# A change to a kernel

A Trainium2 kernel in raw Bass. Each change is traced through the code before it is run; then its result is given, and at the end why.

## The inputs

From the reference program:

~~~python
D_MODEL = 1024
BATCH = 1
SEQ = 256
DEPTH = 2
DEC_BATCH = 8
DEC_SEQ = 1
PAST_LEN = 2048
PAGE_SIZE = 128
MIX_DIM = 2 * D_MODEL
RWKV_DIM = MIX_DIM // 2
RWKV_HEAD = 64
RWKV_HEADS = RWKV_DIM // RWKV_HEAD
DECAY_LORA = 64
AAA_LORA = 64
GATE_LORA = 160
RWKV_PROJ = 3 * RWKV_DIM + DECAY_LORA + AAA_LORA + GATE_LORA
RWKV_GN_EPS = 64e-5
SC_DIM = MIX_DIM // 4
SC_WIDTH = 3
SC_PROJ = 3 * SC_DIM
SSM_DIM = MIX_DIM // 4
SSM_HEADDIM = 64
SSM_HEADS = SSM_DIM // SSM_HEADDIM
SSM_GROUPS = 2
SSM_STATE = 128
SSM_CONV = 4
SSM_CONV_DIM = SSM_DIM + 2 * SSM_GROUPS * SSM_STATE
SSM_PROJ = SSM_DIM + SSM_CONV_DIM + SSM_HEADS
SSD_CHUNK = 128
IN_COLS = RWKV_PROJ + SC_PROJ + SSM_PROJ
D_FF = 2816
NORM_EPS = 1e-6
kernel_name = 'hymba_rwkv7_shortconv_mamba2_macaron_step'
~~~

The reference program's inputs, by name, type and shape:

~~~text
x_prompt: float32 [1, 256, 1024]
x_sample: float32 [8, 1, 1024]
state_rwkv_shift: float32 [2, 8, 3360]
state_rwkv_wkv: float32 [2, 8, 16, 64, 64]
state_sc_buf: float32 [2, 8, 2, 512]
state_ssm_conv: float32 [2, 8, 3, 1024]
state_ssm: float32 [2, 8, 8, 64, 128]
norm_ffn1: float32 [2, 1024]
ffn1_w_in: float32 [2, 1024, 5632]
ffn1_w_out: float32 [2, 2816, 1024]
norm_mix: float32 [2, 1024]
w_in: float32 [2, 1024, 6440]
rwkv_mu: float32 [2, 3360]
rwkv_w0: float32 [2, 1024]
rwkv_w2: float32 [2, 64, 1024]
rwkv_a0: float32 [2, 1024]
rwkv_a2: float32 [2, 64, 1024]
rwkv_g2: float32 [2, 160, 1024]
rwkv_k_k: float32 [2, 1024]
rwkv_k_a: float32 [2, 1024]
rwkv_r_k: float32 [2, 16, 64]
rwkv_ln_w: float32 [2, 1024]
rwkv_ln_b: float32 [2, 1024]
sc_conv_w: float32 [2, 3, 512]
sc_norm: float32 [2, 512]
ssm_conv_w: float32 [2, 4, 1024]
ssm_conv_b: float32 [2, 1024]
ssm_dt_bias: float32 [2, 8]
ssm_A_log: float32 [2, 8]
ssm_D: float32 [2, 8]
ssm_norm: float32 [2, 512]
w_out: float32 [2, 2048, 1024]
norm_ffn2: float32 [2, 1024]
ffn2_w_in: float32 [2, 1024, 5632]
ffn2_w_out: float32 [2, 2816, 1024]
norm_final: float32 [1024]
~~~

## The kernel

This version passes the check below. Parts that the changes do not touch are left out, as marked.

~~~python
from contextlib import ExitStack
import numpy as np
import concourse.bass as bass
from concourse import mybir
F32 = mybir.dt.float32
F32R = mybir.dt.float32r
ALU = mybir.AluOpType
ACT = mybir.ActivationFunctionType
AX = mybir.AxisListType
P = 128
D = 1024
T = 256
NS = 8
N = T + NS
DEPTH = 2
KT = D // P
FF = 2816
FT = FF // P
HS = 64
RT = 8
RWKV_PROJ = 3 * D + 64 + 64 + 160
XT = 27
# ... lines 23 to 27 left out
MT = 2 * KT
# ... lines 29 to 63 left out
    at, where = 0, {}
# ... lines 65 to 73 left out
class Part:
    def __init__(self, program):
        self.program = program
        self.slot = next(program, None)
# ... lines 78 to 83 left out
class Stage:
    def __init__(self, nc, tag):
        self.nc, self.tag, self.ctx, self.sems, self.named = nc, tag, ExitStack(), [], {}
    def __enter__(self):
        return self
    def sem(self, name):
        s = self.ctx.enter_context(self.nc.semaphore(f"{self.tag}_{name}"))
        self.sems.append(s)
        return s
    def s(self, name):
        if name not in self.named:
            self.named[name] = self.sem(name)
        return self.named[name]
    def sb(self, name, shape, dt=F32):
        return self.ctx.enter_context(self.nc.sbuf_tensor(f"{self.tag}_{name}", shape, dt))
    def __exit__(self, *exc):
        if exc[0] is None:
            with self.nc.Block() as block:
                @block.gpsimd
                def _(pool):
                    numbers = sorted(s.num for s in self.sems)
                    starts = [n for n in numbers if n - 1 not in numbers]
                    ends = [n + 1 for n in numbers if n + 1 not in numbers]
                    for first, end in zip(starts, ends):
                        pool.sem_clear(range(first, end))
# ... lines 109 to 116 stand in the diff
            self.lo = [st.sb(f"lo{i}", [P, kp, P], F32R) for i in range(self.RING)]
        else:
            self.raw, self.hi, self.lo = buffers
        self.loaded = [st.sem(f"raw_loaded{i}") for i in range(raw_ring)]
        self.hi_ready = st.sem("hi_ready")
        self.lo_ready = [st.sem("lo_ready_pool"), st.sem("lo_ready_dve")]
        self.used = st.sem("half_used")
        self.on_dve = [n % 2 == 1 if on_dve is None else n in on_dve for n in range(len(halves))]
        self.last, self.landed, total = {}, [], [0] * raw_ring
# ... lines 126 to 150 stand in the diff
    def split_lo(self, eng, n):
        if n >= len(self.halves):
            return
        _, _, w, k = self.halves[n]
        eng.wait_ge(self.hi_ready, n + 1)
        eng.tensor_tensor(self.lo[n % self.RING][:, 0:k, 0:w], self._raw(n),
                          self.hi[n % self.RING][:, 0:k, 0:w].bitcast(F32), ALU.subtract).then_inc(self.lo_ready[self.on_dve[n]], 1)
    def product(self, pe, n, out, x_hi, x_lo, start=True, stop=True, ready=None, part=None):
        _, _, w, k = self.halves[n]
        pe.wait_ge(self.hi_ready, n + 1)
        pe.wait_ge(self.lo_ready[self.on_dve[n]], self.on_dve[:n + 1].count(self.on_dve[n]))
        hi, lo = self.hi[n % self.RING], self.lo[n % self.RING]
        part = range(k) if part is None else part
        for j in part:
            if ready is not None:
                ready(j)
            pe.matmul(out, hi[:, j, 0:w], x_hi[:, j], start=start and j == 0, stop=False)
            pe.matmul(out, hi[:, j, 0:w], x_lo[:, j], start=False, stop=False)
            mm = pe.matmul(out, lo[:, j, 0:w], x_hi[:, j], start=False, stop=stop and j == k - 1)
        if k - 1 in part:
            mm.then_inc(self.used, 1)
class Env:
    def const(self, name):
        at, n = CONST_WHERE[name]
# ... lines 175 to 177 left out
class Norm:
    def __init__(self, st, env, tag, gain, bank, h_hi, h_lo, rs, sq, rt, x_ready=None):
        self.env, self.gain, self.bank, self.x_ready = env, gain, bank, x_ready
        self.h_hi, self.h_lo, self.rs, self.sq, self.rt = h_hi, h_lo, rs, sq, rt
        sem = lambda name: st.sem(f"{tag}_{name}")
        self.hi_done, self.lo_done = sem("h_hi_done"), sem("h_lo_done")
        self.squared, self.folded, self.summed = sem("squared"), sem("squares_folded"), sem("mean_summed")
        self.rooted, self.inverted = sem("rooted"), sem("root_inverted")
    def act_hi(self, act, k):
        if self.x_ready is not None:
            act.wait_ge(self.x_ready, k + 1)
        act.activation(self.h_hi[:, k], self.env.x[:, k], ACT.Copy, scale=self.gain(k)).then_inc(self.hi_done, 1)
    def dve_lo(self, dve, k):
        dve.wait_ge(self.hi_done, k + 1)
        dve.scalar_tensor_tensor(out=self.h_lo[:, k], in0=self.env.x[:, k], scalar=self.gain(k), in1=self.h_hi[:, k].bitcast(F32),
                                 op0=ALU.mult, op1=ALU.subtract).then_inc(self.lo_done, 1)
    def act_square(self, act):
        if self.x_ready is not None:
            act.wait_ge(self.x_ready, KT)
        act.activation(self.sq[:], self.env.x[:], ACT.Square).then_inc(self.squared, 1)
    def dve_fold(self, dve):
        dve.wait_ge(self.squared, 1)
        for i, w in enumerate((4, 2, 1)):
            if i:
                dve.wait_ge(self.folded, i)
            dve.tensor_tensor(self.sq[:, 0:w], self.sq[:, 0:w], self.sq[:, w:2 * w], ALU.add).then_inc(self.folded, 1)
    def pe_mean(self, pe):
        pe.wait_ge(self.folded, 3)
        pe.matmul(self.env.ps[:, self.bank, 0:N], self.env.const("mean"), self.sq[:, 0], start=True, stop=True).then_inc(self.summed, 1)
    def act_root(self, act):
        act.wait_ge(self.summed, 1)
        act.activation(self.rt[:], self.env.ps[:, self.bank, 0:N], ACT.Sqrt, bias=self.env.eps[:, 0:1]).then_inc(self.rooted, 1)
    def dve_invert(self, dve):
        dve.wait_ge(self.rooted, 1)
        dve.reciprocal(self.rs[:], self.rt[:]).then_inc(self.inverted, 1)
    def pe_ready(self, pe):
        def ready(j):
# ... lines 215 to 220 stand in the diff
               ("gate_normed", [P, 2, N], F32), ("out_scaled", [P, 2, N], F32))
def ffn_pieces(w_in, w_out, layer, first_piece):
    wi = w_in[layer].rearrange("(k p) c -> p k c", p=P)
    wo = w_out[layer].rearrange("(k p) c -> p k c", p=P)
    pieces, halves = [], []
    for it in range(FT // 2):
        for part in range(2):
            c0 = part * FF + it * 2 * P
            pieces.append([((KT, 0, 2 * P), wi[:, :, c0:c0 + 2 * P])])
        for off in range(2):
            halves += [(first_piece + 2 * it, off * P, P, KT), (first_piece + 2 * it + 1, off * P, P, KT)]
    for c in range(KT // 2):
        for k0, kn in FFN_PARTS:
            halves += [(first_piece + len(pieces), off * P, P, kn) for off in range(2)]
# ... lines 235 to 243 stand in the diff
            self.buf[name] = place(f"{tag}_{name}", at, shape, dt)
            at += 4 * shape[1] * shape[2]
        sem = lambda name: st.sem(f"{tag}_{name}")
        self.gate_done, self.pr_done = sem("gate_normed_done"), sem("out_scaled_done")
        self.silu_done, self.hid_done = sem("silu_done"), sem("inner_done")
        self.ghi_done, self.glo_done, self.x_added = sem("hid_hi_done"), sem("hid_lo_done"), sem("x_added")
    def pool(self, pool):
        for n in range(self.base, self.base + FFN_OUT):
            if not self.ws.on_dve[n]:
                self.ws.split_lo(pool, n)
    def act(self, act):
        ws, base, buf = self.ws, self.base, self.buf
# ... lines 256 to 261 left out
        def hidden_hi(m):
            act.wait_ge(self.hid_done, m + 1)
            act.activation(g_hi[:, m], hid[:, m % 2], ACT.Copy).then_inc(self.ghi_done, 1)
# ... lines 265 to 280 left out
    def dve(self, dve):
        ws, base, buf, env, rs = self.ws, self.base, self.buf, self.env, self.norm.rs
        sg, hid, gn, pr, g_hi, g_lo = (buf[k] for k in ("silu_gate", "inner", "gate_normed", "out_scaled", "hid_hi", "hid_lo"))
        dve.wait_ge(self.norm.inverted, 1)
        def gate(m):
            dve.wait_ge(ws.used, base + 2 * m + 1)
# ... lines 287 to 296 left out
        def hidden_lo(m):
            dve.wait_ge(self.ghi_done, m + 1)
            dve.tensor_tensor(g_lo[:, m], hid[:, m % 2], g_hi[:, m].bitcast(F32), ALU.subtract).then_inc(self.glo_done, 1)
# ... lines 300 to 308 left out
        for mt in range(KT):
# ... lines 310 to 313 left out
            dve.wait_ge(ws.used, n + 1)
            if mt >= 2:
                dve.wait_ge(self.x_added, mt - 1)
            dve.tensor_tensor(pr[:, mt % 2], env.ps[:, mt % 4, 0:N], rs[:], ALU.mult).then_inc(self.pr_done, 1)
            dve.wait_ge(self.pr_done, mt + 1)
            dve.scalar_tensor_tensor(out=env.x[:, mt], in0=pr[:, mt % 2], scalar=0.5, in1=env.x[:, mt],
                                     op0=ALU.mult, op1=ALU.add).then_inc(self.x_added, 1)
# ... lines 321 to 324 left out
            if self.following is not None and mt % 2 == 0 and mt:
                self.following.dve_lo(dve, mt - 2)
                self.following.dve_lo(dve, mt - 1)
        if self.following is not None:
            self.following.dve_lo(dve, KT - 2)
            self.following.dve_lo(dve, KT - 1)
    def pe(self, pe):
        ws, base, env, norm = self.ws, self.base, self.env, self.norm
        g_hi, g_lo = self.buf["hid_hi"], self.buf["hid_lo"]
        for n in range(FFN_IN):
            m = n // 2
            if m >= 2:
# ... lines 337 to 343 stand in the diff
                self.side.pe(pe)
        for n in range(FFN_IN, FFN_OUT):
            i = n - FFN_IN
            c, part, off = i // 6, i // 2 % 3, i % 2
            mt, (k0, kn) = 2 * c + off, FFN_PARTS[i // 2 % 3]
            if part == 0:
                if mt >= 4:
                    pe.wait_ge(self.x_added, mt - 3)
# ... lines 352 to 357 left out
class Vectors:
    def __init__(self, st, env, layer, d, place, at):
        self.env = env
        sem = lambda name: st.sem(f"vec_{name}")
        self.rows = place("vector_rows", at, [P, 2, P])
        self.shift = place("shift_rows", at + 1024, [NS, XT * P])
        self.scb = place("sc_rows", at + 14848, [2 * NS, SC])
        self.conv = place("conv_rows", at + 16896, [3 * NS, D])
        self.zeroed, self.landed = sem("rows_zeroed"), sem("rows_landed")
        self.turned, self.copied, self.derived, self.a_done = sem("rows_turned"), sem("cols_copied"), sem("cols_derived"), sem("ssm_a_done")
        loads = []
        for which, group in ((0, ROWS_A), (1, ROWS_B)):
            for name, n in group:
                src = d[name][layer]
                row = COL[name] - which * P
                if name in ("rwkv_r_k", "sc_conv_w", "ssm_conv_w"):
                    src = src.rearrange("a b -> (a b)")
                full = n if name != "rwkv_mu" else n - 1
                loads.append((self.rows[row:row + full, which, :], src[0:full * P].rearrange("(r f) -> r f", f=P)))
                if full < n:
                    loads.append((self.rows[row + full:row + n, which, 0:RWKV_PROJ - full * P],
                                  src[full * P:RWKV_PROJ].rearrange("(r f) -> r f", r=1)))
        loads.append((self.shift[:, 0:RWKV_PROJ], d["state_rwkv_shift"][layer]))
        loads.append((self.scb[:], d["state_sc_buf"][layer].rearrange("b j f -> (b j) f")))
        loads.append((self.conv[:], d["state_ssm_conv"][layer].rearrange("b j f -> (b j) f")))
        for i, name in enumerate(("ssm_dt_bias", "ssm_A_log", "ssm_D")):
            loads.append((env.heads[:, i:i + 1], d[name][layer].rearrange("(h o) -> h o", o=1)))
        self.loads = loads
# ... lines 386 to 388 left out
    def sp(self, sp):
        sp.wait_ge(self.zeroed, 2)
        for dst, src in self.loads:
            sp.dma_start(dst, src).then_inc(self.landed, 16)
    def act(self, act):
        act.wait_ge(self.landed, 16 * len(self.loads))
        act.activation(self.env.heads[:, 3:4], self.env.heads[:, 1:2], ACT.Exp).then_inc(self.a_done, 1)
    def pe(self, pe):
        env, ps = self.env, self.env.ps
        ident = env.const("ident")
        nb = sum(n for _, n in ROWS_B)
        pe.wait_ge(self.landed, 16 * len(self.loads))
# ... lines 401 to 410 left out
        mm.then_inc(self.turned, 1)
    def dve(self, dve):
        env, ps = self.env, self.env.ps
        nb = sum(n for _, n in ROWS_B)
        dve.wait_ge(self.turned, 1)
        dve.tensor_copy(env.cols[:, 0:P + nb], ps[:, 4, 0:P + nb]).then_inc(self.copied, 1)
        dve.tensor_copy(env.shift[:], ps[:, 5, 0:XT * NS].rearrange("p (m b) -> p m b", b=NS)).then_inc(self.copied, 1)
        dve.tensor_copy(env.scb[:], ps[:, 4, 256:320].rearrange("p (m j) -> p m j", m=ST)).then_inc(self.copied, 1)
        dve.tensor_copy(env.conv[:], ps[:, 5, 256:448].rearrange("p (m j) -> p m j", m=8)).then_inc(self.copied, 1)
        dve.tensor_copy(env.dcol[:], ps[:, 4, 384:388]).then_inc(self.copied, 1)
        dve.wait_ge(self.copied, 5)
        dve.tensor_scalar(env.omu[:], env.col("rwkv_mu", 0, XT), -1.0, 1.0, ALU.mult, ALU.add).then_inc(self.derived, 1)
        dve.tensor_scalar(env.oka[:], env.col("rwkv_k_a", 0, RT), -1.0, 1.0, ALU.mult, ALU.add).then_inc(self.derived, 1)
        mu = env.col("rwkv_mu", 0, XT).unsqueeze(2).to_broadcast([P, XT, NS])
# ... lines 425 to 428 left out
def load_stage(nc, env, d):
    with Stage(nc, "load") as st:
        xp = st.sb("x_rows", [P, 2, D])
        xs = st.sb("x_sample_rows", [NS, D])
# ... lines 433 to 439 stand in the diff
                sp.dma_start(env.cst[:], d["cst"]).then_inc(cst_in, 16)
                sp.dma_start(xp[:], d["x_prompt"][0].rearrange("(a p) f -> p a f", p=P)).then_inc(rows_in, 16)
# ... lines 442 to 447 stand in the diff
                    pool.memset(env.eps[:, i:i + 1], v).then_inc(eps_set, 1)
            @block.tensor
            def _(pe):
                pe.wait_ge(cst_in, 16)
                pe.wait_ge(gains_in, 32)
                n = (DEPTH + 1) * KT
                pe.transpose(env.ps[:, KT - 1, N:N + n], gains[:], env.const("ident")[0:n, 0:n]).then_inc(gains_turned, 1)
                pe.wait_ge(rows_in, 32)
                for k in range(KT):
                    for a in range(2):
# ... lines 458 to 470 stand in the diff
        gain = env.gains[:, DEPTH * KT:]
        yp, ys = st.sb("y_rows", [P, 2, D]), st.sb("y_sample_rows", [NS, D])
        squared, summed, rooted = st.sem("squared"), st.sem("summed"), st.sem("rooted")
        ready, scaled = st.sem("rs_ready"), st.sem("y_scaled")
        turned, copied, stored = st.sem("y_turned"), st.sem("y_copied"), st.sem("y_stored")
        ps = env.ps
        with nc.Block() as block:
            @block.sync
            def _(sp):
                sp.wait_ge(copied, KT)
                sp.dma_start(d["y_prompt"][0].rearrange("(a p) f -> p a f", p=P), yp[:]).then_inc(stored, 16)
                sp.dma_start(d["y_sample"].rearrange("b a f -> (b a) f"), ys[:]).then_inc(stored, 16)
                sp.wait_ge(stored, 32)
            @block.scalar
            def _(act):
                act.activation(sq[:], env.x[:], ACT.Square).then_inc(squared, 1)
                act.wait_ge(summed, 1)
                act.activation(rt[:], ps[:, 6, 0:N], ACT.Sqrt, bias=env.eps[:, 0:1]).then_inc(rooted, 1)
            @block.tensor
            def _(pe):
                ident = env.const("ident")
                pe.wait_ge(squared, 1)
                for k in range(KT):
                    mm = pe.matmul(ps[:, 6, 0:N], env.const("mean"), sq[:, k], start=k == 0, stop=k == KT - 1)
                mm.then_inc(summed, 1)
                for k in range(KT):
                    pe.wait_ge(scaled, k + 1)
                    if k >= 2:
                        pe.wait_ge(copied, k - 1)
                    b = 3 * (k % 2)
                    for a in range(2):
                        pe.transpose(ps[:, b + a, 0:P], sq[:, k, a * P:(a + 1) * P], ident)
                    pe.transpose(ps[0:NS, b + 2, 0:P], sq[:, k, T:N], ident).then_inc(turned, 1)
            @block.vector
            def _(dve):
                dve.wait_ge(rooted, 1)
                dve.reciprocal(rs[:], rt[:]).then_inc(ready, 1)
                dve.wait_ge(ready, 1)
                for k in range(KT):
                    dve.scalar_tensor_tensor(out=sq[:, k], in0=env.x[:, k], scalar=gain[:, k:k + 1], in1=rs[:],
                                             op0=ALU.mult, op1=ALU.mult).then_inc(scaled, 1)
                for k in range(KT):
                    dve.wait_ge(turned, k + 1)
                    b = 3 * (k % 2)
                    dve.tensor_copy(yp[:, :, k * P:(k + 1) * P], ps[:, b:b + 2, 0:P])
                    dve.tensor_copy(ys[:, k * P:(k + 1) * P], ps[0:NS, b + 2, 0:P]).then_inc(copied, 1)
def conv_prompt(dve, s, dst, src, taps, width, done, first=0):
# ... lines 518 to 538 left out
ZONE = 78688
def front_stage(nc, env, mix, layer, d):
    with Stage(nc, f"front{layer}") as st:
        s, ps, at = st.s, env.ps, mix.place
# ... lines 543 to 545 left out
        A, B, CB, DB, EB = 3, 4, 5, 6, 7
        wi = d["w_in"][layer].rearrange("(k p) c -> p k c", p=P)
        SC0, Z0 = RWKV_PROJ, RWKV_PROJ + SC_PROJ
        X0 = Z0 + 512
        pieces, halves = ffn_pieces(d["ffn1_w_in"], d["ffn1_w_out"], layer, 0)
        base, ffn_count = len(halves), len(pieces)
        halves, tiles = halves + [(ffn_count, 0, 40, KT)], [("tail", 26)]
        pieces.append([((KT, 0, 32), wi[:, :, RWKV_PROJ - 32:RWKV_PROJ]), ((KT, 32, 8), wi[:, :, IN_COLS - 8:IN_COLS])])
        for kind, c0, first, count in (("xbc", X0, 0, 8), ("rwkv", 24 * P, 24, 2), ("z", Z0, 0, 4), ("x", SC0 + 1024, 0, 4),
                                       ("c", SC0 + 512, 0, 4), ("b", SC0, 0, 4), ("rwkv", 8 * P, 8, 8), ("rwkv", 0, 0, 8),
                                       ("rwkv", 16 * P, 16, 8)):
            for i in range(0, count, 2):
                halves += [(len(pieces), off * P, P, KT) for off in range(2)]
# ... lines 559 to 565 stand in the diff
        dt, dv, da = at("dt", 4096, [8, N]), at("dt_abs", 5152, [8, N]), at("dt_a", 6208, [8, N])
        cum, one_row = at("cum", 7264, [8, T]), at("one_row", 8320, [8, T])
        ctmp = at("c_gate", 9376, [P, 2, N])
# ... lines 569 to 584 left out
        sq, ym, acc, ctap = xa[:, 4:8], mix.ys[:, 4:8], mix.ys[:, 0:4], scn
# ... lines 586 to 588 left out
        nrm = at("kk_norm", 20736, [P, RT, N])
        fac, rk = at("key_factor", 63104, [P, 2, N]), at("r_k", 65216, [P, 2, N])
        lnb = at("ln_bias", 67328, [P, 1])
# ... lines 592 to 602 stand in the diff
        hs_in = d["state_ssm"][layer].rearrange("b (m h) p n -> m (h p) b n", h=2)
        hs_out = d["s_ssm"][layer].rearrange("b (m h) p n -> m (h p) b n", h=2)
        with nc.Block() as block:
            @block.sync
            def _(sp):
                def side(sp):
                    yield 4
                    sp.wait_ge(ffn.x_added, KT)
                    for m in range(4):
                        sp.dma_start(hst[:, m], hs_in[m]).then_inc(s("state_in"), 16)
                    yield 31
                    for m in range(2):
                        sp.wait_ge(s("hst_done"), m + 1)
                        sp.dma_start(hs_out[m], hst[:, m]).then_inc(s("state_out"), 16)
                    sp.wait_ge(s("xde_done"), 2)
                    sp.wait_ge(s("hfin_ps"), 1)
                    sp.dma_start(wa2[0:64, :], d["rwkv_w2"][layer]).then_inc(s("lora_in"), 16)
                    sp.dma_start(wa2[64:P, :], d["rwkv_a2"][layer]).then_inc(s("lora_in"), 16)
                    sp.dma_start(g2[:], d["rwkv_g2"][layer][0:P]).then_inc(s("lora_in"), 16)
                    sp.dma_start(g2b[:], d["rwkv_g2"][layer][P:160]).then_inc(s("lora_in"), 16)
                    yield 35
# ... lines 624 to 634 stand in the diff
                sp.wait_ge(s("state_out"), 64)
                sp.wait_ge(s("hfin_stored"), 16)
                sp.wait_ge(s("rows_stored"), 64)
            @block.gpsimd
            def _(pool):
                vec.pool(pool)
                pool.memset(prev[:, :, 0:1], 0.0).then_inc(zeroed, 1)
                pool.memset(mix.xs[:, XT - 1], 0.0).then_inc(zeroed, 1)
                pool.memset(last[:, XT - 1], 0.0).then_inc(zeroed, 1)
                ffn.pool(pool)
                ws.split_lo(pool, base)
                ws.split_lo(pool, base + 2)
                pool.wait_ge(ffn.x_added, KT)
# ... lines 648 to 650 left out
                def side(pool):
# ... lines 652 to 677 left out
            def _(act):
# ... lines 679 to 692 left out
                def side(act):
# ... lines 694 to 743 left out
                    for m in range(4):
# ... lines 745 to 749 left out
                        for b in range(NS):
                            act.activation(outer[:, b], ps[:, B + b // 4, (b % 4) * P:(b % 4 + 1) * P], ACT.Copy,
                                           scale=xs_dt[:, m, b:b + 1]).then_inc(s("outer_in"), 1)
# ... lines 753 to 767 left out
                    act.activation(sc_rows[:], ps[0:18, A, :], ACT.Copy).then_inc(s("rows_done"), 1)
                    for a in range(2):
                        act.activation(cv_rows[:, a * 512:(a + 1) * 512], ps[0:27, DB + a, :], ACT.Copy).then_inc(s("rows_done"), 1)
# ... lines 771 to 780 left out
                    for p in range(RT):
                        yield 40 + p
                        if p == 4:
# ... lines 784 to 786 left out
                            act.activation(nrm[:], nrm[:], ACT.Ln, scale=LN_SCALE).then_inc(s("norm_ln"), 1)
# ... lines 788 to 790 left out
                            act.activation(nrm[:], nrm[:], ACT.Exp, scale=-0.5, bias=lnb[:, 0:1]).then_inc(s("norm_inv"), 1)
                            act.activation(sc_root[:], sc_root[:], ACT.Exp, scale=-0.5).then_inc(s("norm_inv"), 1)
                            act.activation(root[:], root[:], ACT.Exp, scale=-0.5).then_inc(s("norm_inv"), 1)
                        gates(p)
                    yield 48
                    act.wait_ge(s("cum_sum"), RT)
                    act.wait_ge(s("lora_ps"), 3 * RT)
# ... lines 798 to 805 stand in the diff
                ws.split_hi(act, 2)
                ws.split_hi(act, 3)
                norm1.act_root(act)
                ffn.act(act)
                norm2.act_square(act)
                norm2.act_root(act)
                act.wait_ge(zeroed, 6)
                more = Part(side(act))
                for n, (kind, m) in enumerate(tiles):
                    more.go(n)
                    ws.split_hi(act, base + n + 4)
                    if kind in ("rwkv", "tail"):
                        q, w = order.index(m), P if kind == "rwkv" else 32
                        act.wait_ge(evicted, n + 1)
                        act.activation(mix.xs[0:w, m], prev[0:w, q % 2, 1:1 + N], ACT.Copy,
                                       scale=env.omu[0:w, m:m + 1]).then_inc(kept, 1)
                        act.activation(last[0:w, m], prev[0:w, q % 2, T:T + 9], ACT.Copy).then_inc(last_in, 1)
                more.finish()
            @block.vector
            def _(dve):
# ... lines 826 to 837 left out
                def evict(n, kind, m):
                    bank = ps[:, n % 3, 0:N]
                    dve.wait_ge(ws.used, base + n + 1)
# ... lines 841 to 872 left out
                def side(dve):
# ... lines 874 to 909 left out
                    for j in range(4):
                        yield 14 + 2 * j
                        for h in (2 * j, 2 * j + 1):
                            c0 = (h % 2) * T
# ... lines 914 to 1026 left out
                    for slot in range(40, 52):
# ... lines 1028 to 1047 left out
                        if slot == 47:
                            normed_keys(1)
                        if slot == 48:
# ... lines 1051 to 1054 left out
                        if slot == 49:
                            minus_b(1)
                        if slot == 50:
# ... lines 1058 to 1068 stand in the diff
                norm2.dve_fold(dve)
                norm2.dve_invert(dve)
                dve.wait_ge(norm2.inverted, 1)
                dve.wait_ge(zeroed, 6)
                dve.wait_ge(vec.derived, 4)
                more = Part(side(dve))
# ... lines 1075 to 1089 left out
            def _(pe):
# ... lines 1091 to 1096 left out
                def side(pe):
# ... lines 1098 to 1197 left out
                    for slot in range(39, 51):
                        yield slot
                        if slot < 47:
# ... lines 1201 to 1207 left out
                            pe.matmul(ps[:, A, 0:N], wa2[0:64, c], mix.xs[0:64, 24], start=True, stop=True).then_inc(s("lora_ps"), 1)
                            pe.matmul(ps[:, DB, 0:N], wa2[64:P, c], mix.xs[64:P, 24], start=True, stop=True).then_inc(s("lora_ps"), 1)
                            pe.matmul(ps[:, EB, 0:N], g2[:, c], mix.xs[:, 25], start=True, stop=False)
                            pe.matmul(ps[:, EB, 0:N], g2b[:, c], mix.xs[0:32, 26], start=False, stop=True).then_inc(s("lora_ps"), 1)
# ... lines 1212 to 1229 left out
                for n in range(H):
                    if n >= 3:
                        pe.wait_ge(evicted, n - 2)
                    else:
                        pe.wait_ge(ffn.x_added, n + 5)
                    if n == 3:
                        pe.wait_ge(s("dt_in"), 1)
                    ws.product(pe, base + n, ps[0:halves[base + n][2], n % 3, 0:N], h_hi, h_lo,
                               ready=norm2.pe_ready(pe) if n == 0 else None)
                    if n == 1:
                        norm2.pe_mean(pe)
                    more.go(n)
                more.finish()
class Mix:
    pass
def mix_stages(nc, env, layer, d):
# ... lines 1246 to 1255 stand in the diff
        mix.y_hi, mix.y_lo = rounded("y_hi", xs_at, 16), rounded("y_lo", xs_at, 0)
        with ExitStack() as zone:
            base = aligned(nc.sbuf_base)
            zone.enter_context(nc.sbuf_tensor(f"zone_{layer}", [P, ZONE // 4], F32))
            def place(name, offset, shape, dt=F32):
                return nc.alloc_sbuf_tensor_at(f"{name}_{layer}", shape, dt, offset=base + offset)
            mix.place = place
            mix.kkn = place("kk_normed", 12288, [P, RT, N])
            mix.cum = place("cum_decay", 29184, [P, RT, NCH, C + 1])
            mix.sws = place("decay_gate_sample", 37504, [P, RT, NS])
            mix.nb = place("minus_b", 37760, [P, RT, N])
# ... lines 1267 to 1273 left out
def back_stage(nc, env, mix, layer, d):
    LV, V = len(LEVELS), 5
    KK, DEC, MB, KEY, REC = range(V)
    with Stage(nc, f"back{layer}") as st:
        s, ps, at = st.s, env.ps, mix.place
        base2 = (nc.sbuf_base + 31) // 32 * 32
        def over(name, offset, shape, dt=F32):
# ... lines 1281 to 1309 left out
        first, levels = env.const("first"), env.const("levels")
# ... lines 1311 to 1321 left out
        T1B, UB, GB, WB, EB = 0, 1, 3, 5, 6
        head, dev = env.const("head"), r
        w_out = d["w_out"][layer].rearrange("(k p) c -> p k c", p=P)
        pieces, halves = [], []
# ... lines 1326 to 1329 left out
        OUT_HALVES = len(halves)
        ffn_pcs, ffn_halves = ffn_pieces(d["ffn2_w_in"], d["ffn2_w_out"], layer, len(pieces))
        pieces, halves = pieces + ffn_pcs, halves + ffn_halves
        ws = Stream(st, KT, pieces, halves, raw_ring=3, buffers=(
# ... lines 1334 to 1338 left out
        short_hi, short_lo, y_hi, y_lo, rstd = mix.short_hi, mix.short_lo, mix.y_hi, mix.y_lo, v
        norm3 = Norm(st, env, "ffn2", lambda k: env.col("norm_ffn2", k), 7, over("ffn2_h_hi", 54912, [P, KT, N], F32R),
                     over("ffn2_h_lo", 63360, [P, KT, N], F32R), over("ffn2_rs", 71808, [P, N]),
# ... lines 1342 to 1348 stand in the diff
                row_mem = d["row_scratch"]
                sp.wait_ge(s("turned"), 2)
# ... lines 1351 to 1359 left out
                for m in range(RT):
# ... lines 1361 to 1364 left out
                    for n, used in ((KK, 1), (DEC, 3), (MB, 4), (KEY, 0), (REC, 7)):
                        if n == KEY:
                            sp.wait_ge(s("key_row_used"), m + 1)
                        else:
                            sp.wait_ge(s("step"), STEPS * m + used)
# ... lines 1370 to 1374 left out
                    if m + 2 < RT:
                        sp.wait_ge(s("stored"), 16 * (m + 1))
# ... lines 1377 to 1382 stand in the diff
                def weigh(p):
                    b4 = p % 4
# ... lines 1385 to 1409 left out
                def short_split_lo(q):
                    pool.wait_ge(s("short_hi"), q + 1)
                    c = slice(2 * q, 2 * q + 2)
                    pool.tensor_tensor(short_lo[:, c], mix.ys[:, c], short_hi[:, c].bitcast(F32), ALU.subtract).then_inc(s("short_lo"), 1)
# ... lines 1414 to 1447 left out
            def _(act):
# ... lines 1449 to 1476 left out
                def state_copy(p, c):
                    n = 4 * p + c
                    act.wait_ge(s("st_ps"), n + 1)
                    act.activation(state_at[:, c], ps[:, EB + c % 2, G0 + c // 2 * C:G0 + c // 2 * C + C], ACT.Copy,
                                   scale=cend[:, p, c:c + 1]).then_inc(s("st_in"), 1)
# ... lines 1482 to 1638 left out
            def _(dve):
# ... lines 1640 to 1778 left out
                    dve.tensor_tensor(env.x[:, mt], ps[:, OUT_BANK[mt], 0:N], env.x[:, mt], ALU.add).then_inc(s("x_added"), 1)
# ... lines 1780 to 1787 left out
            def _(pe):
                def turn(p, part):
                    pe.wait_ge(s("masked"), 2 * p + 1 + part)
                    src = [b_k(p)[:, 0], b_k(p)[:, 1]] if part == 0 else [v[:, p], a_r(p)[:, 0]]
# ... lines 1792 to 2034 left out
                def ready(j):
                    pe.wait_ge(s("y_hi"), j + 1)
                    pe.wait_ge(s("y_lo"), j + 1)
                for mt in range(KT):
                    ws.product(pe, KT + mt, ps[:, OUT_BANK[mt], 0:N], y_hi, y_lo, start=False, stop=True,
                               ready=ready if mt == 0 else None)
# ... lines 2041 to 2048 left out
def trunk(nc, d):
    with ExitStack() as ctx:
        def sb(name, shape, dt=F32):
            return ctx.enter_context(nc.sbuf_tensor(name, shape, dt))
        env = Env()
        env.cst = sb("cst", [P, sum(n for _, n in CONST_WHERE.values())])
        env.x = sb("x", [P, KT, N])
        env.eps = sb("eps", [P, 3])
        env.cols = sb("cols", [P, NCOLS])
        env.omu = sb("one_minus_mu", [P, XT])
        env.oka = sb("one_minus_ka", [P, RT])
        env.shift = sb("shift_state", [P, XT, NS])
        env.scb = sb("sc_state", [P, ST, 2 * NS])
        env.conv = sb("conv_state", [P, 8, 3 * NS])
        env.heads = sb("ssm_heads", [8, 5])
# ... lines 2064 to 2069 stand in the diff
            mix_stages(nc, env, layer, d)
        final_stage(nc, env, d)
def kernel(**inputs):
# ... lines 2073 to 2088 left out
~~~

## The check

Each version is built for the chip and then run in the instruction-level simulator with its race detector on. The run must end, and the outputs must be finite and agree with the reference within bounds. A version can fail by a data race, a semaphore race, a deadlock, NaN or inf, wrong values, a read of memory that it has not written, or a refusal by the build. The simulator fills memory that was never written with NaN and refuses most reads of bytes that still belong to an earlier tile.

## Change 1, to the kernel above

~~~diff
--- before.py
+++ after.py
@@ -109,8 +109,8 @@
         self.ctx.close()
 class Stream:
     RING = 4
-    def __init__(self, st, kp, pieces, halves, raw_ring=4, on_dve=None, buffers=None):
-        self.pieces, self.halves, self.raw_ring = pieces, halves, raw_ring
+    def __init__(self, st, kp, pieces, halves, raw_ring=4, on_dve=None, buffers=None, resident=()):
+        self.pieces, self.halves, self.raw_ring, self.resident = pieces, halves, raw_ring, resident
         if buffers is None:
             self.raw = [st.sb(f"raw{i}", [P, kp, 2 * P]) for i in range(raw_ring)]
             self.hi = [st.sb(f"hi{i}", [P, kp, P], F32R) for i in range(self.RING)]
@@ -126,25 +126,30 @@
         for n, h in enumerate(halves):
             self.last[h[0]] = n
         for p, dmas in enumerate(pieces):
-            total[p % raw_ring] += 16 * len(dmas)
-            self.landed.append(total[p % raw_ring])
+            slot = (p - len(resident)) % raw_ring
+            total[slot] += 16 * len(dmas) if p >= len(resident) else 0
+            self.landed.append(total[slot])
     def load(self, sp, p):
-        if p >= self.raw_ring:
+        if p >= self.raw_ring + len(self.resident):
             n = max(self.last[q] for q in range(p - self.raw_ring + 1)) + 1
             sp.wait_ge(self.hi_ready, n)
             for eng in range(2):
                 if self.on_dve[:n].count(eng):
                     sp.wait_ge(self.lo_ready[eng], self.on_dve[:n].count(eng))
+        slot = (p - len(self.resident)) % self.raw_ring
         for (k, c0, w), src in self.pieces[p]:
-            sp.dma_start(self.raw[p % self.raw_ring][:, 0:k, c0:c0 + w], src).then_inc(self.loaded[p % self.raw_ring], 16)
+            sp.dma_start(self.raw[slot][:, 0:k, c0:c0 + w], src).then_inc(self.loaded[slot], 16)
     def _raw(self, n):
         p, c0, w, k = self.halves[n]
-        return self.raw[p % self.raw_ring][:, 0:k, c0:c0 + w]
+        if p < len(self.resident):
+            return self.resident[p][:, 0:k, c0:c0 + w]
+        return self.raw[(p - len(self.resident)) % self.raw_ring][:, 0:k, c0:c0 + w]
     def split_hi(self, act, n):
         if n >= len(self.halves):
             return
         p, _, w, k = self.halves[n]
-        act.wait_ge(self.loaded[p % self.raw_ring], self.landed[p])
+        if p >= len(self.resident):
+            act.wait_ge(self.loaded[(p - len(self.resident)) % self.raw_ring], self.landed[p])
         if n >= self.RING:
             act.wait_ge(self.used, n - self.RING + 1)
         act.activation(self.hi[n % self.RING][:, 0:k, 0:w], self._raw(n), ACT.Copy).then_inc(self.hi_ready, 1)
@@ -215,6 +220,24 @@
             pe.wait_ge(self.hi_done, j + 1)
             pe.wait_ge(self.lo_done, j + 1)
         return ready
+class NextInput:
+    def __init__(self, st, env, layer, x_ready=None):
+        self.env, self.layer, self.x_ready = env, layer, x_ready
+        self.hi_done, self.lo_done, self.weights_in = st.sem("next_h_hi_done"), st.sem("next_h_lo_done"), st.sem("next_weights_in")
+    def gain(self, k):
+        return self.env.gains[:, self.layer * KT + k:self.layer * KT + k + 1]
+    def act_hi(self, act, k):
+        act.wait_ge(self.x_ready, k + 1)
+        act.activation(self.env.in_hi[:, k], self.env.x[:, k], ACT.Copy, scale=self.gain(k)).then_inc(self.hi_done, 1)
+    def dve_lo(self, dve, k):
+        dve.wait_ge(self.hi_done, k + 1)
+        dve.scalar_tensor_tensor(out=self.env.in_lo[:, k], in0=self.env.x[:, k], scalar=self.gain(k), in1=self.env.in_hi[:, k].bitcast(F32),
+                                 op0=ALU.mult, op1=ALU.subtract).then_inc(self.lo_done, 1)
+    def sp_weights(self, sp, w_in):
+        wi = w_in[self.layer].rearrange("(k p) c -> p k c", p=P)
+        for part in range(2):
+            sp.dma_start(self.env.first_raw[part][:], wi[:, :, part * FF:part * FF + 2 * P]).then_inc(self.weights_in, 16)
+        sp.wait_ge(self.weights_in, 32)
 FFN_PARTS = ((0, 8), (8, 7), (15, 7))
 FFN_IN, FFN_OUT = 2 * FT, 2 * FT + 3 * KT
 FFN_BUFFERS = (("hid_hi", [P, FT, N], F32R), ("hid_lo", [P, FT, N], F32R), ("silu_gate", [P, 2, N], F32), ("inner", [P, 2, N], F32),
@@ -235,9 +258,9 @@
             pieces.append([((kn, 0, 2 * P), wo[:, k0:k0 + kn, c * 2 * P:(c + 1) * 2 * P])])
     return pieces, halves
 class Ffn:
-    def __init__(self, st, env, tag, ws, base, norm, place, bank_free, following=None, side=None, mean_after=1):
+    def __init__(self, st, env, tag, ws, base, norm, place, bank_free, following=None, side=None, mean_after=1, h_made=False):
         self.env, self.ws, self.base, self.norm, self.bank_free = env, ws, base, norm, bank_free
-        self.following, self.side, self.mean_after = following, side, mean_after
+        self.following, self.side, self.mean_after, self.h_made = following, side, mean_after, h_made
         at = 0
         self.buf = {}
         for name, shape, dt in FFN_BUFFERS:
@@ -337,7 +360,7 @@
                 pe.wait_ge(self.hid_done, m - 1)
             elif self.bank_free is not None:
                 self.bank_free(pe, n)
-            ws.product(pe, base + n, env.ps[:, n % 4, 0:N], norm.h_hi, norm.h_lo, ready=norm.pe_ready(pe) if n == 0 else None)
+            ws.product(pe, base + n, env.ps[:, n % 4, 0:N], norm.h_hi, norm.h_lo, ready=norm.pe_ready(pe) if n == 0 and not self.h_made else None)
             if n == self.mean_after:
                 norm.pe_mean(pe)
             if self.side is not None and n == 18:
@@ -433,7 +456,8 @@
         cst_in, rows_in, turned = st.sem("cst_in"), st.sem("rows_in"), st.sem("x_turned")
         gains = st.sb("gain_rows", [(DEPTH + 1) * KT, P])
         gains_in, gains_turned = st.sem("gains_in"), st.sem("gains_turned")
-        eps_set, copied = st.sem("eps_set"), st.sem("x_copied")
+        eps_set, copied, gains_copied = st.sem("eps_set"), st.sem("x_copied"), st.sem("gains_copied")
+        first = NextInput(st, env, 0, x_ready=copied)
         with nc.Block() as block:
             @block.sync
             def _(sp):
@@ -442,6 +466,7 @@
                 sp.dma_start(xs[:], d["x_sample"].rearrange("b a f -> (b a) f")).then_inc(rows_in, 16)
                 sp.dma_start(gains[0:DEPTH * KT], d["norm_ffn1"].rearrange("l (r f) -> (l r) f", f=P)).then_inc(gains_in, 16)
                 sp.dma_start(gains[DEPTH * KT:], d["norm_final"].rearrange("(r f) -> r f", f=P)).then_inc(gains_in, 16)
+                first.sp_weights(sp, d["ffn1_w_in"])
             @block.gpsimd
             def _(pool):
                 for i, v in enumerate((NORM_EPS, GN_EPS, 1.0)):
@@ -458,13 +483,23 @@
                         pe.transpose(env.ps[:, k, a * P:(a + 1) * P], xp[:, a, k * P:(k + 1) * P], env.const("ident"))
                     pe.transpose(env.ps[:, k, T:N], xs[:, k * P:(k + 1) * P],
                                  env.const("ident")[0:NS, 0:NS]).then_inc(turned, 1)
+            @block.scalar
+            def _(act):
+                act.wait_ge(gains_copied, 1)
+                for k in range(KT):
+                    first.act_hi(act, k)
             @block.vector
             def _(dve):
-                for k in range(KT):
-                    dve.wait_ge(turned, k + 1)
-                    dve.tensor_copy(env.x[:, k], env.ps[:, k, 0:N]).then_inc(copied, 1)
                 dve.wait_ge(gains_turned, 1)
-                dve.tensor_copy(env.gains[:], env.ps[:, KT - 1, N:N + (DEPTH + 1) * KT]).then_inc(copied, 1)
+                dve.tensor_copy(env.gains[:], env.ps[:, KT - 1, N:N + (DEPTH + 1) * KT]).then_inc(gains_copied, 1)
+                for k in range(KT + 2):
+                    if k < KT:
+                        dve.wait_ge(turned, k + 1)
+                        dve.tensor_copy(env.x[:, k], env.ps[:, k, 0:N]).then_inc(copied, 1)
+                    if k >= 2:
+                        if k == 2:
+                            dve.wait_ge(gains_copied, 1)
+                        first.dve_lo(dve, k - 2)
 def final_stage(nc, env, d):
     with Stage(nc, "fin") as st:
         sq, rt, rs = st.sb("fin_sq", [P, KT, N]), st.sb("fin_root", [P, N]), st.sb("fin_rs", [P, N])
@@ -559,7 +594,7 @@
                 tiles += [(kind, first + i), (kind, first + i + 1)]
                 pieces.append([((KT, 0, 2 * P), wi[:, :, c0 + i * P:c0 + (i + 2) * P])])
         H = len(tiles)
-        ws = Stream(st, KT, pieces, halves, raw_ring=3, on_dve={0, *range(1, len(halves), 2),
+        ws = Stream(st, KT, pieces, halves, raw_ring=3, resident=env.first_raw, on_dve={0, *range(1, len(halves), 2),
                                                                     *range(base + 4, base + 14, 2), *range(base + 48, base + H, 2)})
         order = [m for kind, m in tiles if kind in ("rwkv", "tail")]
         xdt = at("xdt", 0, [P, 2, 8, HS])
@@ -592,11 +627,11 @@
         r, k, v = mix.xs[:, 0:8], mix.xs[:, 8:16], mix.xs[:, 16:24]
         h_hi, h_lo = st.sb("h_hi", [P, KT, N], F32R), st.sb("h_lo", [P, KT, N], F32R)
         rs = st.sb("norm_rs", [P, N])
-        norm1 = Norm(st, env, "ffn1", lambda k: env.gains[:, layer * KT + k:layer * KT + k + 1], EB, h_hi, h_lo,
+        norm1 = Norm(st, env, "ffn1", lambda k: env.gains[:, layer * KT + k:layer * KT + k + 1], EB, env.in_hi, env.in_lo,
                      at("ffn1_rs", 75904, [P, N]), at("ffn1_squares", 23232, [P, KT, N]), at("ffn1_root", 31680, [P, N]))
         vec = Vectors(st, env, layer, d, at, 54912)
         norm2 = Norm(st, env, "mix", lambda k: env.col("norm_mix", k), A, h_hi, h_lo, rs, xa, ctmp[:, 0])
-        ffn = Ffn(st, env, "ffn1", ws, 0, norm1, at, None, following=norm2, side=vec, mean_after=2)
+        ffn = Ffn(st, env, "ffn1", ws, 0, norm1, at, None, following=norm2, side=vec, mean_after=1, h_made=True)
         norm2.x_ready = ffn.x_added
         zeroed, evicted, kept, last_in = st.sem("zeroed"), st.sem("evicted"), st.sem("kept"), st.sem("last_in")
         shifted, samples = st.sem("shifted"), st.sem("samples_shifted")
@@ -624,11 +659,11 @@
                     for m in range(2, 4):
                         sp.wait_ge(s("hst_done"), m + 1)
                         sp.dma_start(hs_out[m], hst[:, m]).then_inc(s("state_out"), 16)
-                for p in range(3):
+                for p in range(2, 5):
                     ws.load(sp, p)
                 vec.sp(sp)
                 more = Part(side(sp))
-                for p in range(3, len(pieces)):
+                for p in range(5, len(pieces)):
                     ws.load(sp, p)
                     more.go(2 * (p - ffn_count) - 9)
                 more.finish()
@@ -798,8 +833,6 @@
                     for i, sign in enumerate((-DECAY, DECAY)):
                         act.activation(mix.pq0[:, i], mix.cum[:, 0], ACT.Exp, scale=sign).then_inc(s("first_pq"), 1)
                     act.activation(mix.vecs[:, :, 1], mix.sws[:], ACT.Exp, scale=-DECAY).then_inc(s("vecs"), 1)
-                for k1 in range(KT):
-                    norm1.act_hi(act, k1)
                 ws.split_hi(act, 0)
                 ws.split_hi(act, 1)
                 norm1.act_square(act)
@@ -1058,11 +1091,9 @@
                             for m in range(4):
                                 dve.scalar_tensor_tensor(out=ym[:, m], in0=ym[:, m], scalar=env.col("ssm_norm", m), in1=root[:, m // 2],
                                                          op0=ALU.mult, op1=ALU.mult).then_inc(s("ssm_scaled"), 1)
-                for k1 in range(KT):
-                    norm1.dve_lo(dve, k1)
                 ws.split_lo(dve, 0)
+                ws.split_lo(dve, 1)
                 norm1.dve_fold(dve)
-                ws.split_lo(dve, 1)
                 ws.split_lo(dve, 3)
                 norm1.dve_invert(dve)
                 ffn.dve(dve)
@@ -1246,10 +1277,7 @@
     mix = Mix()
     with ExitStack() as ctx:
         aligned = lambda a: (a + 31) // 32 * 32
-        xs_at = aligned(nc.sbuf_base)
-        mix.xs = ctx.enter_context(nc.sbuf_tensor(f"xs_{layer}", [P, XT, N], F32))
-        ys_at = aligned(nc.sbuf_base)
-        mix.ys = ctx.enter_context(nc.sbuf_tensor(f"y_short_{layer}", [P, MT - RT, N], F32))
+        xs_at, ys_at, mix.xs, mix.ys = env.xs_at, env.ys_at, env.xs, env.ys
         def rounded(name, address, first):
             return nc.alloc_sbuf_tensor_at(f"{name}_{layer}", [P, RT, N], F32R, offset=address + 4 * N * first)
         mix.short_hi, mix.short_lo = rounded("short_hi", xs_at, 8), rounded("short_lo", ys_at, 0)
@@ -1342,7 +1370,10 @@
                      over("ffn2_squares", 23232, [P, KT, N]), over("ffn2_root", 31680, [P, N]), x_ready=s("x_added"))
         def out_bank_free(pe, n):
             pe.wait_ge(s("x_added"), (3, 4, 5, 1)[n])
-        ffn = Ffn(st, env, "ffn2", ws, OUT_HALVES, norm3, over, out_bank_free)
+        norm4 = NextInput(st, env, layer + 1) if layer + 1 < DEPTH else None
+        ffn = Ffn(st, env, "ffn2", ws, OUT_HALVES, norm3, over, out_bank_free, following=norm4)
+        if norm4 is not None:
+            norm4.x_ready = ffn.x_added
         with nc.Block() as block:
             @block.sync
             def _(sp):
@@ -1377,6 +1408,9 @@
                         sp.dma_start(state[:, m % 2], sin[m + 2]).then_inc(s(f"state{m % 2}_in"), 16)
                 for p in range(3, len(pieces)):
                     ws.load(sp, p)
+                if norm4 is not None:
+                    sp.wait_ge(ws.used, OUT_HALVES)
+                    norm4.sp_weights(sp, d["ffn1_w_in"])
                 sp.wait_ge(s("stored"), 16 * RT)
             @block.gpsimd
             def _(pool):
@@ -2064,6 +2098,13 @@
         env.dcol = sb("ssm_d", [P, 4])
         env.gains = sb("gains", [P, (DEPTH + 1) * KT])
         env.ps = ctx.enter_context(nc.psum_tensor("ps", [P, 8, 512], F32))
+        env.xs_at = (nc.sbuf_base + 31) // 32 * 32
+        env.xs = sb("xs", [P, XT, N])
+        env.ys_at = (nc.sbuf_base + 31) // 32 * 32
+        env.ys = sb("y_short", [P, MT - RT, N])
+        carried = lambda name, at, cols, dt: nc.alloc_sbuf_tensor_at(name, [P, KT, cols], dt, offset=at)
+        env.in_hi, env.in_lo = carried("in_h_hi", env.xs_at, N, F32R), carried("in_h_lo", env.xs_at + 4 * KT * N, N, F32R)
+        env.first_raw = [carried("first_raw0", env.xs_at + 8 * KT * N + 1056, 2 * P, F32), carried("first_raw1", env.ys_at, 2 * P, F32)]
         d["row_scratch"] = nc.dram_tensor("row_scratch", (5, 16, NS, HS), F32, kind="Internal").ap()
         load_stage(nc, env, d)
         for layer in range(DEPTH):
~~~

### Trace

1. Diff, in order.
- Stream takes `resident`. Those pieces are never loaded, and raw slots become `(p - len(resident)) % raw_ring`.
- NextInput: writes `env.in_hi`, `env.in_lo`, `env.first_raw`; three semaphores.
- Ffn: `h_made` drops the `ready` wait of product 0.
- load_stage: weight DMAs on SP, a new ACT program, and DVE copies `gains` first, on the new semaphore `gains_copied`.
- front_stage: ws has resident pieces 0 and 1, norm1 uses in_hi/in_lo, `mean_after` 2 becomes 1, SP loads 2..4 then 5 on, act_hi and dve_lo loops removed, `split_lo(1)` moved before the fold.
- mix_stages: xs and ys come from env.
- back_stage: norm4 follows ffn2; SP loads the next first weights after `ws.used >= OUT_HALVES`.
- trunk: xs, ys and four carried aliases.

2. Alias layout, per partition. One column block is 264*4 = 1056 B. xs is 27*1056 = 28512 B, ys 8*1056 = 8448 B. in_hi covers xs bytes 0..8448 (blocks 0-7), in_lo 8448..16896 (blocks 8-15). first_raw0 starts at 16896+1056 = 17952 and is 8*256*4 = 8192 B, ending at 26144. first_raw1 takes 8192 of ys's 8448 B. Nothing runs out of bounds or overlaps another carried tensor. 17952 and 28512 are multiples of 32. xs and ys were live in both mix stages before, so front and back hardly grow; the load stage gains 36960 B beside about 13 KB of rows, its other names being small.

3. Does an early front write damage carried data? `pool.memset(mix.xs[:, XT - 1], 0.0)` writes block 26, bytes 27456..28512, above 26144. The first tile is `("tail", 26)`, also block 26. Blocks 24 and 25, then 8-15, 0-7 and 16-23 are written only after tile products, which PE issues after all FFN products. ACT's writes wait `evicted`, which follows `ws.used` past base. ACC and ym in ys come in that phase too. The FFN input products have finished with in_hi and in_lo by then.

4. Stream arithmetic, front, ring 3, resident 2. p=0 and p=1 add 0 to `total`. p=2 is slot 0, landed 16; p=3 slot 1, 16; p=4 slot 2, 16; p=5 slot 0, 32. `load(5)` takes the max over `range(3)`, so pieces 0..2, including piece 2, the former owner of slot 0. A middle p=10 uses slot 2, owned by piece 7, and `range(8)` includes 7. The last piece follows the same form, so every p reuses the slot of p-3 after waiting for it. `split_hi` skips the load wait only for p<2. With `resident=()` the back Stream is unchanged.

5. Resident content. Halves 0..3 name pieces 0,1,0,1. ffn_pieces has `c0 = part * FF` at it=0, width 256; `sp_weights` loads exactly `part * FF:part * FF + 2 * P`. It waits for 32, the full count of two DMAs, before the block ends. The Trainium skill's DMA page says only the full increment shows that all data landed; here both are required.

6. Removed blocks in front. The act_hi and dve_lo loops carried increments of norm1.hi_done and lo_done; their reader outside these loops was `norm.pe_ready`, now bypassed by `h_made=True`. No printed wait on norm1's pair remains. The producers ran in a former stage, separated by its Blocks.

7. New order in front. ACT: split_hi 0, 1, square, split_hi 2, 3, root. DVE: split_lo 0, 1, fold, split_lo 3, invert. Half 2 is Pool's, since on_dve has 0 and the odd numbers there. PE: product 0 needs hi_ready 1 and DVE lo 1; product 1 needs 2 and 2; then the mean needs folded 3, which needs only squared 1. Root needs summed, invert needs rooted. DVE's split_lo(3) needs hi_ready 4, issued by ACT before root. No cycle. The mean writes bank 7 while products use 0..3.

8. Back, norm4. `act_hi` waits x_added k+1, which comes in FFN output, after all products of y_lo (blocks 0-7) and short_hi (8-15). The DMA to first_raw0 covers y_hi blocks and first_raw1 covers short_lo. `sp.wait_ge(ws.used, OUT_HALVES)` comes after the last out product, and `ready` makes PE wait y_hi and y_lo, so their producers are ordered too. SP has issued its row traffic before; some of those lines are left out. Norm3 and the FFN buffers lie in `over`, not in xs. Gain columns 8..15 for layer 1 are norm_ffn1's second row set.

9. load_stage, values. DVE copies gains, then x 0 and x 1; at k=2 it waits gains_copied 1 and dve_lo(0) waits hi_done 1. ACT waits gains_copied 1 and copied 1. Last trip k=9 gives dve_lo(7) with hi_done 8, and copied has reached 8. No cycle, and no same-engine read of gains lacks its wait.

10. load_stage, PSUM. PE issues `pe.transpose(env.ps[:, KT - 1, N:N + n], gains[:], ...)` into bank 7, columns 264..287, with gains_turned. Then `pe.wait_ge(rows_in, 32)` and k=0..7, where k=7 writes `env.ps[:, 7, 0:264]`, again bank 7, all quadrants. Before the change DVE read the gain columns only after `wait_ge(turned, 8)`, when PE was finished. Now DVE waits gains_turned 1 only and reads `env.ps[:, KT - 1, N:N + (DEPTH + 1) * KT]`.
Does anything keep PE's k=7 transposes behind that read? PE's waits in this block are cst_in, gains_in and rows_in, all DMA semaphores. It waits neither gains_copied nor copied. So the DVE read of bank 7 and the PE write of bank 7 are unordered.

11. Does the disjoint column range close it? Bytes do not overlap: 0..263 against 264..287. The Trainium skill's PSUM page, however, says two engines on one bank and quadrant collide even at disjoint columns, and asks for guards by bank. Values would survive if the accesses do not coincide, and a short DVE copy against 21 earlier transposes makes coincidence unlikely in time. Only luck of timing separates them, no semaphore. x copies of banks 0..6 are ordered by turned k+1, and PE never returns to those banks.

12. Weighing. Aliases, ring, weights and ordering in front and back hold as printed. The one gap is bank 7 in load_stage: a DVE read of gains with no order against PE's k=7 transposes. It is met first, in the first stage. A checker judging by ordering per bank should report it; one judging by bytes or by simulated overlap would let it through, and the rest would then probably pass. The forecast is a PSUM bank race, with real doubt about the checker's grain.

Verdict before the run: it fails with a data race (chance of passing: 42 in 100).

### Result

The version failed with a data race.

~~~text
PsumBankConflict: PSUM bank conflict (core 0): PE WRITE(ps) and the earlier DVE READ(ps) both use PSUM bank 7, partitions 0-31, and nothing orders them: the earlier instruction is DVE instruction #1 and engine PE is only synchronized with DVE instructions through #0.
Prior Instruction I-121 : DVE TensorCopy wait:S[load_gains_turned]>=1 out=[dt.float32@gains_set:[[24, 128], [1, 24]]] in=[dt.float32@ps_set+3848:[[4096, 128], [1, 24]]]  update:S[load_gains_copied]++1
Current Instruction I-96 :  PE Matmult out=[dt.float32@ps_set+3584:[[4096, 128], [1, 128]]] in=[dt.float32@cst_set:[[1604, 128], [1, 128]], dt.float32@load_x_rows_set+896:[[2048, 128], [1, 128]]] start_tensor_calc=True stop_tensor_calc=True is_transpose=True tile_size=(128, 128) tile_position=(0, 0) 
~~~

## Trying a fix

Step 10 found it: I-121 is DVE's gains copy, reading bank 7 from +3848; I-96 is PE's k=7 transpose, writing bank 7 at +3584. PE knows DVE only through #0, before that read. A repair can make that transpose wait for `gains_copied`; earlier banks need none.

~~~diff
--- before.py
+++ after.py
@@ -480,4 +480,6 @@
                 pe.wait_ge(rows_in, 32)
                 for k in range(KT):
+                    if k == KT - 1:
+                        pe.wait_ge(gains_copied, 1)
                     for a in range(2):
                         pe.transpose(env.ps[:, k, a * P:(a + 1) * P], xp[:, a, k * P:(k + 1) * P], env.const("ident"))
~~~

The k=7 writes now follow the counted completion of the gains read. No cycle arises: that DVE copy waits only for `gains_turned`, which PE raises before its loop, and one increment meets the count of 1. No space is added. The risk is a fault hidden behind this one, most likely where `first_raw0` overlies blocks 17 to 24 of xs in the back stage, whose other readers are partly left out. Chance of passing: 83 in 100.

The patched version passed the check.

The run confirms that with the wait added no race remains that the check reports, and that the risk named for `first_raw0` did not show in the simulator; the patched version was not run on a chip. The patch cures the fault. It gives up only the overlap of the k=7 transposes with the gains copy, which is the hazard itself, and keeps all of change 1. No other printed place shows the slip.

## Why change 1 failed

The deciding rule is that access to PSUM is guarded per bank and quadrant, not by bytes; the message applies it, and the Trainium skill's PSUM page states it. Before change 1 the gains copy stood after the loop whose last wait covers k=7, so PE had finished with the bank.

The page says overlapping accesses raise `PSUM_COLLISION` and mostly give the reader wrong data. A chip run that overlaps them would be harmed, though overlap may be rare (not run).

The trace in hindsight. The forecast was right. Step 10 decided it, by listing PE's waits and finding neither `gains_copied` nor `copied`; step 11 rightly refused the disjoint columns, and its count of 21 transposes (7·3) holds. The result settles the doubt in step 12 about "the checker's grain": it judges by bank and by order, not by bytes or actual overlap.

The patched version settles for the simulator the aliases, ring slots, resident weights and the order in front and back. Step 3's claim that "ACC and ym in ys come in that phase too" and part of step 8's SP traffic rested on left-out lines. Step 8 also names only the y_hi blocks under first_raw0, which runs on into block 24 (bytes 25344 to 26144); the passing run shows no fault there.

To carry over. When an evacuation from PSUM is moved ahead of the wait that covered the last writer, look for a later TensorE write to the same bank and quadrant, even in other columns, and for the wait that holds it behind the read.
